# A change to a kernel

A Trainium2 kernel in raw Bass. Each change is traced through the code before it is run; then its result is given, and at the end why.

## The inputs

From the reference program:

~~~python
D_MODEL = 1024
BATCH = 1
SEQ = 512
DEPTH = 2
DEC_BATCH = 8
DEC_SEQ = 4
PAST_LEN = 2048
PAGE_SIZE = 128
HEAD_DIM = 64
NSA_W = D_MODEL // 2
GM_W = D_MODEL // 4
POOL_W = D_MODEL // 4
MIX_W = NSA_W + GM_W + POOL_W
N_HEADS = NSA_W // HEAD_DIM
N_KV_HEADS = 2
GROUP = N_HEADS // N_KV_HEADS
CMP_STRIDE = 16
CMP_LEN = 2 * CMP_STRIDE
CMP_HID = HEAD_DIM
SLC_BLOCK = 64
SLC_TOPK = 16
WINDOW = 512
WIN_QB = 128
SLC_QC = 32
FORCE_SCORE = 1.0e4
ROPE_THETA = 10000.0
SCALE = HEAD_DIM ** -0.5
GM_HEADS = GM_W // HEAD_DIM
GM_CHUNK = 128
POOL_GROUPS = 4
POOL_GW = POOL_W // POOL_GROUPS
POOL_WINDOWS = (2, 4, 8, 16)
POOL_HIST = max(POOL_WINDOWS) - 1
D_FF = 256 * ((8 * D_MODEL // 3 + 255) // 256)
ALPHA = (2 * DEPTH) ** 0.25
BETA = (8 * DEPTH) ** -0.25
LN_EPS = 1e-5
Q_W = N_HEADS * HEAD_DIM
KV_W = 2 * N_KV_HEADS * HEAD_DIM
GATE_W = 3 * N_HEADS
N_IN = SPLITS[-1] + POOL_W
kernel_name = 'nsa_gmlp_pool_hybrid_step'
~~~

The reference program's inputs, by name, type and shape:

~~~text
x_prompt: float32 [1, 512, 1024]
x_sample: float32 [8, 4, 1024]
cache_kv_cmp: float32 [2, 160, 128, 2, 2, 64]
cache_kv_slc: float32 [2, 160, 128, 2, 2, 64]
state_kv_win: float32 [2, 8, 512, 2, 2, 64]
state_pool: float32 [2, 8, 15, 256]
page_table: int32 [8, 16]
ln_g: float32 [2, 3, 1024]
ln_b: float32 [2, 3, 1024]
ffn_w_in: float32 [2, 2, 1024, 5632]
ffn_w_out: float32 [2, 2, 2816, 1024]
w_in: float32 [2, 1024, 2072]
w_o: float32 [2, 1024, 1024]
cmp_pe: float32 [2, 2, 32, 64]
cmp_w1: float32 [2, 2, 32, 64, 64]
cmp_w2: float32 [2, 2, 64, 64]
gm_ln_g: float32 [2, 256]
gm_ln_b: float32 [2, 256]
gm_ws: float32 [2, 4, 128, 128]
gm_b: float32 [2, 4, 128]
pool_w: float32 [2, 4, 64, 64]
pool_scale: float32 [2, 256]
~~~

## The kernel

This version passes the check below. Parts that the changes do not touch are left out, as marked.

~~~python
import numpy as np
import concourse.bass as bass
from concourse import mybir
from contextlib import ExitStack
F32 = mybir.dt.float32
FR = mybir.dt.float32r
BF16 = mybir.dt.bfloat16
I32 = mybir.dt.int32
ACT = mybir.ActivationFunctionType
ALU = mybir.AluOpType
X = mybir.AxisListType.X
ds = bass.ds
P = 128
DEPTH, D, DFF = 2, 1024, 2816
TP, B, TS = 512, 8, 4
NS = B * TS
T = TP + NS
TH = T // 2
KD, KF = D // P, DFF // P
# ... lines 20 to 23 left out
CW, NCH = 352, 6
PJW = CW * NCH
C_KV, C_GT, C_U, C_V, C_P = 512, 1280, 1304, 1560, 1816
NT = TP // P
ROWS = [P] * NT + [NS]
# ... lines 29 to 46 left out
NC_S, NC_P = PAST // 16 - 1, TP // 16 - 1
NTOP = 13
WINS = (2, 4, 8, 16)
NWI, NWO, NCR = 50, 22, 18
NW0 = NWI // 2 - 2
# ... lines 52 to 57 stand in the diff
_at = 0
for _n, _w in (("cos", 5 * 32), ("sin", 5 * 32), ("ident", P), ("ones", P), ("cadd", 4 * 31),
               ("wadd", TS), ("nadd", 2 * NS), ("headm", 24), ("selmap", 32), ("band", 4 * 143), ("band0", 4 * 16),
               ("bandh", 4 * 32), ("bandn", 4 * 32), ("tril", P), ("trils", 32), ("idx", 30), ("eps", 1)):
    CONST[_n] = (_at, _w)
# ... lines 63 to 66 left out
for _n, _w in (("ln", 48), ("gmgb", 512), ("ws", 512), ("gmb", 4), ("wss", 128), ("gmbs", 4), ("pw", 256),
# ... lines 68 to 71 left out
def at(l, per_layer, n):
    return l * per_layer + n
def loads_0(l, s):
    return at(l, NW0, s // 2 + 1 - (s > 2) - (s > KF + 8))
def tile_of(u):
    return NT - 1 - u // 16
def step(l, steps, name):
    return at(l, len(steps), steps.index(name) + 1)
def build(nc, x_in, wi, wo, cmp_t, slc_k, slc_v, win_k, win_v, win_rows, hist_rows, table, par, consts, tri,
# ... lines 81 to 83 left out
    sem = lambda n: ctx.enter_context(nc.semaphore(n))
    with ctx:
        x = sb("x", [P, KD, T])
        N_R, N_Q, N_K, N_C = KD * T, 4 * TP, 2 * TP, 2 * 4096
        at_m = -(-nc.sbuf_base // 32) * 32
        N_KC, N_VC = B * NC_S, B * P
        AT_KC = N_R + N_Q + N_K + N_C + P - NS
        M = sb("M", [P, AT_KC + max(N_KC + N_VC, 4 * T)])
# ... lines 92 to 97 left out
        H = sb("H", [P, KF * T])
# ... lines 99 to 101 left out
        XS = N_R + N_Q + N_K + N_C - 2 * KD * T
        kcT = M[:, AT_KC:AT_KC + N_KC].rearrange("p (b n) -> p b n", b=B)
        vc = M[:, AT_KC + N_KC:AT_KC + N_KC + N_VC].rearrange("p (b n) -> p b n", b=B)
        over = nc.alloc_sbuf_tensor_at
        wi_hi = over("wi_hi", [P, 2, 16, P], FR, offset=at_m)
        wo_hi = [over("wo_hi%d" % p, [P, KF * P], FR, offset=at_m + 4 * (XS - (p + 1) * KF * P)) for p in range(2)]
        KH = (4, 6, KF)
        h_hi = [over("h_hi%d" % n, [P, b - a, T], FR, offset=at_m + 4 * o)
                for n, (a, b, o) in enumerate(((0, KH[0], AT_KC), (KH[0], KH[1], 0), (KH[1], KH[2], XS)))]
        h_lo = over("h_lo", [P, KF, T], FR, offset=at_h)
# ... lines 112 to 117 stand in the diff
        xs_flat = over("xs", [P, 2 * KD * T + P - NS], FR, offset=at_m + 4 * XS)
        xs = xs_flat[:, 0:2 * KD * T].rearrange("p (a k t) -> p a k t", a=2, k=KD)
        Qblk = sb("Qblk", [P, B, 2, TS, 4])
        hidb = sb("hidb", [HD, 4, 2, P])
        Z = sb("Z", [P, 3264])
# ... lines 123 to 128 left out
        PS = ctx.enter_context(nc.psum_tensor("PS", [P, 8, 512], F32))
        cat = R[:, :].rearrange("p (k t) -> p k t", k=KD)
        h = H[:, :].rearrange("p (k t) -> p k t", k=KF)
        pj = H[:, 0:5 * PJW].rearrange("p (t c) -> p t c", t=5)
# ... lines 133 to 136 left out
        sil = Z[:, 0:2 * T].rearrange("p (a h t) -> p a h t", a=2, h=2)
        sq = Z[:, 0:T]
        mu, rs = Z[:, 2 * T:3 * T], Z[:, 3 * T:4 * T]
        ysum, qsum = Z[:, 4 * T:5 * T], Z[:, 5 * T:6 * T]
        WOF = WO[:, :, :].rearrange("p a n -> p (a n)")
        pbuf = WOF[:, 0:3 * TP].rearrange("p (a n) -> p a n", a=3)
# ... lines 143 to 146 left out
        ptbuf = WOF[:, 3 * TP:7 * TP].rearrange("p (a c n) -> p a c n", a=2, c=NT)
# ... lines 148 to 168 left out
        pooled = Z[:, 0:2 * T].rearrange("p (a t) -> p a t", a=2)
# ... lines 170 to 192 left out
        wi_done, wo_done, cr_freed = sem("wi_done"), sem("wo_done"), sem("cr_freed")
        sil_ready, gu_freed = sem("sil_ready"), sem("gu_freed")
        y_ready, y_added, sq_ready = sem("y_ready"), sem("y_added"), sem("sq_ready")
        sums_ready, stats_ready, var_ready, std_ready = (sem("sums_ready"), sem("stats_ready"), sem("var_ready"),
# ... lines 197 to 202 stand in the diff
        pe_ready, peb_ready = sem("pe_ready"), sem("peb_ready")
        cm_ready, cm_freed, hp_ready, hid_ready = sem("cm_ready"), sem("cm_freed"), sem("hp_ready"), sem("hid_ready")
        w2_ready, kc_ready = sem("w2_ready"), sem("kc_ready")
        sm_pe, sm_dve, sm_act, sm_toact = sem("sm_pe"), sem("sm_dve"), sem("sm_act"), sem("sm_toact")
# ... lines 207 to 223 left out
        x_split, first_split = sem("x_split"), sem("first_split")
        half_ready, hi_ready, wo_early = sem("half_ready"), sem("hi_ready"), sem("wo_early")
        waited = sem("waited")
        def own(eng):
            eng.sem_inc(waited, 1)
        block = ctx.enter_context(nc.Block())
        @block.sync
        def _(sp):
            def load_wi(l, s, p):
                sp.wait_ge(wi_done, at(l, NWI, s + 1))
                sp.dma_start(WI[:, p, :, :], wi[ds(l * NWI + s, 1), :, :].rearrange("o p (k n) -> p (o k) n", k=16)
                             ).then_inc(wi_full[p], 16)
            def load_third(l, s):
                sp.dma_start(third_raw, wi[ds(l * NWI + s, 1), :, :].rearrange("o p (k n) -> p (o k) n", k=16)
                             ).then_inc(third_full, 16)
            def load_wo(l, s, p):
                sp.wait_ge(wo_done, at(l, NWO, s + 1))
                sp.dma_start(WO[:, p, :], wo[ds(l * NWO + s, 1), :, :].rearrange("o p n -> p (o n)")
# ... lines 242 to 267 left out
            sp.dma_start(x[:, :, TH:T], x_in[:, :, TH:T]).then_inc(x_late, 16)
# ... lines 269 to 275 left out
            with sp.Fori(0, DEPTH) as l:
# ... lines 277 to 293 left out
                sp.wait_ge(wo_done, at(l, NWO, KD + NCH + 2))
# ... lines 295 to 319 left out
                for n in range(2):
                    sp.dma_start(WO[:, 1, n * HALF:(n + 1) * HALF],
                                 wo[ds(l * NWO + NWO - 1, 1), :, n * HALF:(n + 1) * HALF].rearrange("o p n -> p (o n)")
# ... lines 323 to 328 left out
            for a in range(2):
                sp.wait_ge(x_ready, NX * DEPTH - 2 * KD + KD * (a + 1) + 1)
# ... lines 331 to 336 left out
        def _(pool):
# ... lines 338 to 340 left out
            pool.drain()
            nc.gpsimd.tensor_tensor(xs_flat[:, 2 * KD * T:2 * KD * T + P - NS], pad, pad, ALU.subtract)
            pool.drain().then_inc(set_up, 1)
            def low_wo(n, p):
                pool.wait_ge(wo_rounded, n)
                nc.gpsimd.tensor_tensor(wo_lo[:, p, :], WO[:, p, :], wo_hi[p][:, :].bitcast(F32),
                                        ALU.subtract).then_inc(wo_split, 1)
            def load_groups(l, first, src, a):
                for h in range(2):
                    pool.wait_ge(cr_freed, at(l, NCR, first + 1 + 2 * a + h))
                    own(pool)
                    with pool.Fori(2, 4) as j:
                        pages = nc.values_load_multi_w_load_instructions(
                            pt_sb[0:1, ds(4 * NPG * a + NPG * j + LOT * h, LOT)], engines=[mybir.EngineType.Pool],
                            min_val=0, max_val=NPHYS - 1)[1]
                        for n, page in enumerate(pages):
                            pool.dma_start(CR[:, h, ds((LOT * j + n) * P, P)],
                                           src[ds(l * NPHYS + page, 1), :, :].rearrange("o p n -> p (o n)")
                                           ).then_inc(cr_late[h], 16)
            pool.wait_ge(tab_loaded, 16)
            own(pool)
            with pool.Fori(0, DEPTH) as l:
# ... lines 363 to 372 stand in the diff
                lw = lambda t, n: t[ds(l, 1)].rearrange(n)
                pool.dma_start(lw(o_pool_p, "o s n -> (o s) n"), pj[P - 15:P, NT - 1, C_P:C_P + 256]).then_inc(stored, 16)
                load_groups(l, B, slc_k, 0)
                ops = lw(o_pool_s, "o b s n -> (o b) s n")
                pool.dma_start(ops[:, 0:11, :], lw(hist_rows, "o b s n -> (o b) s n")[:, 4:15, :]).then_inc(stored, 16)
                pool.dma_start(lw(o_pool_s, "o b s n -> (o b) s n")[:, 11:15, :],
                               pj[0:NS, NT, C_P:C_P + 256]).then_inc(stored, 16)
# ... lines 380 to 383 left out
                for i, (op, os) in enumerate(((o_cmp_p, o_cmp_s), (o_slc_p, o_slc_s), (o_win_p, None))):
                    c0 = C_KV + 256 * i
                    pool.dma_start(op[ds(l, 1)].rearrange("o (t p) n -> p (o t) n", p=P),
                                   pj[:, 0:NT, c0:c0 + 256]).then_inc(stored, 16)
                    if os is not None:
                        pool.dma_start(lw(os, "o s n -> (o s) n"), pj[0:NS, NT, c0:c0 + 256]).then_inc(stored, 16)
                    else:
                        pool.dma_start(ows[:, 508:512, :], pj[0:NS, NT, c0:c0 + 256]).then_inc(stored, 16)
                pool.wait_ge(gv_ready, at(l, 1, 1))
                own(pool)
                pool.dma_start(lw(o_gv, "o s n -> (o s) n"), pj[0:NS, NT, C_V:C_V + 256]).then_inc(stored, 16)
# ... lines 395 to 401 left out
                low_wo(at(l, NWR, NCH + 1), 0)
                with pool.Fori(1, KD // 2 - 1) as i:
                    for p in range(2):
                        low_wo(at(l, NWR, NCH + p + 1) + 2 * i, p)
# ... lines 406 to 408 left out
        def _(pe):
            def mm(out, lhsT, rhs, start, stop):
                return nc.tensor.matmul(out, lhsT, rhs, start=start, stop=stop, skip_group_check=True)
            def three(out, ws, xk, first, last):
# ... lines 413 to 415 left out
            def half(l, p, a, ws, x_at=None, between=None):
                for k in range(KD):
                    if x_at is not None:
                        pe.wait_ge(x_split, at(l, NX, x_at + KD * a + k + 1))
# ... lines 420 to 427 left out
            def first_half(l, f, x_at, between=None):
                pe.wait_ge(first_split, at(l, 2, f + 1))
                pe.wait_ge(gu_freed, at(l, 44, 22 * f + 1))
                own(pe)
                half(l, 0, 0, w_first, x_at, between)
            def ffn_in(l, f, x_at):
                def item(n, p, low=None):
                    ws = (wi_hi[:, p, :, :], wi_lo[:, p, :, :] if low is None else low)
                    pe.wait_ge(wi_split, at(l, 2 * (KF - 1), (KF - 1) * f) + n)
                    pe.wait_ge(gu_freed, at(l, 44, 22 * f + 1) + n)
# ... lines 438 to 448 left out
                pe.wait_ge(gu_freed, at(l, 44, 22 * f + 2))
# ... lines 450 to 459 left out
            def ffn_out_3(l, bo):
# ... lines 461 to 468 left out
                def begin(i, p, halves=False, first=False):
                    if first and p == 0:
                        pe.wait_ge(wo_split, at(l, NWR - 3, NCH - 2 + 1))
                    elif first:
                        pe.wait_ge(wo_early, at(l, 3, 3))
                    elif not halves:
                        pe.wait_ge(wo_split, at(l, NWR - 3, NCH - 2 + p) + 2 * i)
                    pe.wait_ge(y_added, at(l, NY, y0 + p + 1) + 2 * i)
# ... lines 477 to 485 left out
                def last_pair():
# ... lines 487 to 497 left out
                    pe.drain().then_inc(wo_done, 2)
# ... lines 499 to 504 left out
            def ffn_out(l, f, bo, beside):
                y0 = Y_AT[0]
                pe.wait_ge(gu_freed, at(l, 44, 22 * (f + 1) + 2))
                own(pe)
                def product(p, k, a):
                    return mm(PS[:, 2 * p + a, 0:TH], WO[:, p, k * P:(k + 1) * P],
                              h[:, k, a * TH:(a + 1) * TH], k == 0, k == KF - 1)
                def begin(i, p):
                    pe.wait_ge(wo_full[p], 16 * (at(l, NWO // 2 - p, bo // 2 + 1) + i))
                    pe.wait_ge(y_added, at(l, NY, y0 + p + 1) + 2 * i)
                    own(pe)
                def item(i, p, first=False):
# ... lines 517 to 519 left out
                    for k in range(KF):
                        for a in range(2):
                            last = product(p, k, a)
# ... lines 523 to 526 left out
                def last_item(i, p):
                    begin(i, p)
                    beside(i, p, 0)
                    for a in range(2):
                        for k in range(KF):
                            last = product(p, k, a)
# ... lines 533 to 537 left out
                    pe.drain().then_inc(wo_done, 1)
# ... lines 539 to 542 left out
                        item(i, p)
                item(KD // 2 - 1, 0)
                last_item(KD // 2 - 1, 1)
            def ln_stats(l, s, a):
                pe.wait_ge(sums_ready, at(l, 6, 2 * s + a + 1))
# ... lines 548 to 554 stand in the diff
                                 k == 0, k == KD - 1)
                def chunk(i, p, first=False):
                    if first:
                        pe.wait_ge(wo_early, at(l, 3, 2))
# ... lines 559 to 573 stand in the diff
                            last = product(0, t, k)
                            if k == KD - 1:
# ... lines 576 to 588 stand in the diff
                    pe.wait_ge(tr_freed, at(l, 10, u + 1))
                    if u >= 8:
                        own(pe)
                    bank = PS[:, 5 + u % 2, :]
                    if u < 8:
                        for t in range(NT):
                            if u < 4:
                                src = pj[:, t, u * P:(u + 1) * P]
                            else:
                                c0 = (C_KV + 256, C_KV + 512, C_KV, C_KV + 128)[u - 4]
                                src = pj[:, t, c0:c0 + P]
                            last = nc.tensor.transpose(bank[:, t * P:(t + 1) * P], src, ident)
                    elif u == 8:
                        for g in range(4):
                            last = nc.tensor.transpose(bank[:, g * NS:(g + 1) * NS], pj[0:NS, NT, g * P:(g + 1) * P],
                                                       ident[0:NS, 0:NS])
                    else:
                        for i in range(2):
                            last = nc.tensor.transpose(bank[:, i * NS:(i + 1) * NS],
                                                       pj[0:NS, NT, C_KV + 256 * (i + 1):C_KV + 256 * (i + 1) + P],
                                                       ident[0:NS, 0:NS])
                    last.then_inc(tr_ready, 1)
            def hidden(v, prompt=False):
                for j in range(8):
                    for kv in range(2 if prompt else 1):
# ... lines 614 to 620 left out
                        last = mm(out, w1[:, 8 * (v % 2) + j, :], src, j == 0 and kv == 0, j == 7)
                last.then_inc(cm_ready, 1)
            def compressed(base, v, n):
                c, hb = v % 2, hidb[:, 2 + v % 2, :, :]
                pe.wait_ge(hid_ready, base + v + 2)
                pe.wait_ge(kc_ready, base + v + 1)
# ... lines 627 to 633 left out
            def compress_pe(l):
                pe.wait_ge(wi_full[0], 16 * loads_0(l, KF))
                pe.wait_ge(par_loaded, 16 * at(l, 1, 1))
                pe.wait_ge(gu_freed, at(l, 44, 22 + 2))
# ... lines 638 to 645 left out
            def compress_beside(l):
                def beside(i, p, after):
# ... lines 648 to 650 left out
                    for v in (2 * p, 2 * p + 1):
                        if after:
                            compressed(base, v, NC_S)
                        else:
                            pe.wait_ge(cm_freed, base + v + 1)
                            hidden(v)
                    if not after:
                        pe.drain().then_inc(cr_freed, 1)
                return beside
            def compress_prompt(l):
                base = at(l, 18, 16)
                pe.wait_ge(tr_freed, at(l, 10, 10 + 2))
                for v in range(2):
                    pe.wait_ge(cm_freed, base + v + 1)
# ... lines 665 to 702 left out
            def win_scores(l):
# ... lines 704 to 715 left out
                pe.drain().then_inc(cr_freed, 1)
# ... lines 717 to 726 left out
            def win_values(l):
# ... lines 728 to 739 left out
                pe.drain().then_inc(cr_freed, 1)
            def slc_scores(l, n):
# ... lines 742 to 754 left out
                pe.drain().then_inc(cr_freed, 1)
# ... lines 756 to 770 left out
            def slc_values(l, n):
# ... lines 772 to 785 left out
                pe.drain().then_inc(cr_freed, 1)
# ... lines 787 to 792 left out
            def give_back(l):
                pe.wait_ge(sm_dve, step(l, DVE_STEPS, "outputs_taken"))
                pe.wait_ge(o_freed, at(l, 16, 16))
                pe.drain().then_inc(wi_done, 2)
            def prompt_compressed(l):
                pe.wait_ge(kc_ready, at(l, 18, 18 + 2))
# ... lines 799 to 823 left out
            def prompt_attention(l, pieces):
                def unit(u):
                    return tile_of(u), u // 4 % 4, u // 2 % 2, u % 2
                def scores(u):
# ... lines 828 to 833 left out
                    mm(PS[:, u % 2, n - P:n], TRI[:, 1, :], TRI[:, 0, :], False, True).then_inc(sc_ready, 1)
# ... lines 835 to 916 left out
            def mixer_out(l):
# ... lines 918 to 920 left out
                def begin(n, q):
                    pe.wait_ge(y_added, at(l, NY, Y_AT[1] + 2 * n + q + 1))
                    own(pe)
                for n in range(KD // 2 - 1):
# ... lines 925 to 933 left out
                    pe.drain().then_inc(wi_done, 1)
# ... lines 935 to 945 left out
                pe.drain().then_inc(wi_done, 1)
# ... lines 947 to 988 left out
        def _(act):
            def af(out, in_, func, **kw):
                return nc.scalar.activation(out, in_, func, **kw)
            def round_wi(l, bi, p, i):
                act.wait_ge(wi_full[p], 16 * ((at(l, NWI // 2, bi // 2 + 1) if p else loads_0(l, bi + 4) - 2) + i))
                af(wi_hi[:, p, :, :], WI[:, p, :, :], ACT.Copy).then_inc(wi_rounded, 1)
            def round_wo(l, bo, p, i):
                act.wait_ge(wo_full[p], 16 * (at(l, NWO // 2 - p, bo // 2 + 1) + i))
                af(wo_hi[p][:, :], WO[:, p, :], ACT.Copy).then_inc(wo_rounded, 1)
            def round_first(l, bi):
                act.wait_ge(wi_full[0], 16 * loads_0(l, bi))
                af(wi_first[:, :, :], WI[:, 0, :, :], ACT.Copy).then_inc(wi_rounded, 1)
            def round_third(l, f):
                act.wait_ge(third_full, 16 * at(l, 2, f + 1))
                af(wi_hi[:, 0, :, :], third_raw, ACT.Copy).then_inc(wi_rounded, 1)
            def ffn_in(l, f, bi):
                def silu(i, p):
                    act.wait_ge(wi_done, at(l, NWI, (KF + 6) * f + p + 3) + 2 * i)
                    act.wait_ge(gu_freed, at(l, 44, 22 * f + p + 1) + 2 * i)
                    af(sil[:, p, :, :], PS[:, 4 * p:4 * p + 2, 0:TH], ACT.Silu).then_inc(sil_ready, 1)
# ... lines 1009 to 1021 left out
            def round_pair(l, k):
                n = (k >= KH[0]) + (k >= KH[1])
                o = k - (0, KH[0], KH[1])[n]
                act.wait_ge(gu_freed, at(l, 44, KF + k + 2 + 2))
                af(h_hi[n][:, o:o + 2, :], h[:, k:k + 2, :], ACT.Copy).then_inc(h_rounded, 1)
# ... lines 1027 to 1031 left out
            def round_wm(l, n):
                act.wait_ge(wi_full[n % 2], 16 * (at(l, NWI // 2, (KF + 2) // 2 + 1 + n // 2) if n % 2
                                                  else loads_0(l, KF + 2 + n)))
                af(wm_hi[:, n % 2, :, :], WI[:, n % 2, :, :], ACT.Copy).then_inc(wm_rounded, 1)
            def mixer_out(l):
                for k in range(KD):
                    act.wait_ge(ct_done, at(l, 3, min(max(k - 2, 1), 3)))
                    af(xs[:, 0, k, :], cat[:, k, :], ACT.Copy).then_inc(cat_rounded, 1)
                round_wm(l, 1)
                for k in range(KD - 2):
                    act.wait_ge(y_added, at(l, NY, Y_AT[1] + k + 3))
                    af(sq, x[:, k, :], ACT.Square).then_inc(sq_ready, 1)
                    if k in (1, 3):
                        round_wm(l, k // 2 + 2)
            def square_half(l, s, n, k, a):
                act.wait_ge(y_added, at(l, NY, Y_AT[s] + n + 3))
                af(sq[:, a * TH:(a + 1) * TH], x[:, k, a * TH:(a + 1) * TH], ACT.Square).then_inc(sq_ready, 1)
            def squares_3(l):
                def square(i, p):
                    act.wait_ge(y_added, at(l, NY, Y_AT[2] + p + 3) + 2 * i)
                    af(sq, x[:, ds(2 * i + p, 1), :].rearrange("p o t -> p (o t)"), ACT.Square).then_inc(sq_ready, 1)
# ... lines 1053 to 1059 left out
                for n in range(2):
                    act.wait_ge(end_full[n], 16 * at(l, 1, 1))
                    s = slice(n * HALF, (n + 1) * HALF)
                    af(wo_hi[1][:, s], WO[:, 1, s], ACT.Copy).then_inc(end_rounded, 1)
            def squares(l, beside):
                def square(i, p):
                    beside(i, p)
                    act.wait_ge(y_added, at(l, NY, Y_AT[0] + p + 3) + 2 * i)
                    af(sq, x[:, ds(2 * i + p, 1), :].rearrange("p o t -> p (o t)"), ACT.Square).then_inc(sq_ready, 1)
# ... lines 1069 to 1073 left out
            def deviation(l, s, a):
                act.wait_ge(var_ready, at(l, 6, 2 * s + a + 1))
                r = rs[:, a * TH:(a + 1) * TH]
                af(r, r, ACT.Sqrt, bias=cst("eps")).then_inc(std_ready, 1)
                act.wait_ge(par_loaded, 16 * at(l, 1, 1))
            def rounded(l, s, a, k):
                act.wait_ge(xn_ready, at(l, NX, 2 * KD * s + KD * a + k + 1))
                sl = slice(a * TH, (a + 1) * TH)
                af(xs[:, 0, k, sl], x[:, k, sl], ACT.Identity, bias=lnp[:, s, 1, k:k + 1]).then_inc(hi_ready, 1)
            def shifted(l, s, a, k):
                act.wait_ge(x_split, at(l, NX, 2 * KD * (s + 1) + KD * a + k + 1))
                xk = x[:, k, a * TH:(a + 1) * TH]
                af(xk, xk, ACT.Identity, bias=lnp[:, s, 1, k:k + 1]).then_inc(x_ready, 1)
            def ln(l, s):
# ... lines 1088 to 1123 left out
                if s == 1:
                    round_third(l, 1)
                for k in range(3, KD):
                    shifted(l, s, 1, k)
                if s == 2:
# ... lines 1129 to 1138 stand in the diff
                        take(i, p)
# ... lines 1140 to 1145 stand in the diff
                for r, ts in ((P, slice(0, NT)), (NS, slice(NT, 5))):
                    last = af(pj[0:r, ts, C_U:C_U + 512], pj[0:r, ts, C_U:C_U + 512], ACT.Gelu_apprx_tanh)
                last.then_inc(acts_done, 1)
            def gelu(base, v, n):
                act.wait_ge(hp_ready, base + v + 1)
                act.wait_ge(w2_ready, base + v + 1)
                af(hidb[:, 2 + v % 2, :, 0:n], hidb[:, 0, :, 0:n], ACT.Gelu_apprx_tanh,
                   bias=peb[:, v % 2:v % 2 + 1]).then_inc(hid_ready, 1)
            def compress_pe(l):
                act.wait_ge(pe_ready, at(l, 1, 1))
                af(peb[:, :], PS[0:HD, 7, 0:2], ACT.Copy)
                act.drain().then_inc(peb_ready, 1)
# ... lines 1158 to 1162 left out
            def cmp_exp(l):
                act.wait_ge(sm_toact, step(l, TO_ACT_STEPS, "cmp_maxima"))
                for a in range(2):
                    last = af(cmp_p[:, a, 0:NC_S], PS[:, 5, a * P:a * P + NC_S], ACT.Exp, bias=neg_max[:, 0, a:a + 1],
                              accum_out=row_sum[:, 0, a:a + 1])
                last.then_inc(sm_act, 1)
            def win_exp(l):
                act.wait_ge(sm_toact, step(l, TO_ACT_STEPS, "win_maxima"))
                for a in range(2):
                    last = af(win_p[:, a, :], win_p[:, a, :], ACT.Exp, bias=neg_max[:, 1, a:a + 1],
                              accum_out=row_sum[:, 1, a:a + 1])
                last.then_inc(sm_act, 1)
            def slc_exp(l, a):
                act.wait_ge(sm_toact, step(l, TO_ACT_STEPS, "slc_maxima_%d" % a))
                af(slc_p[:, a, :], slc_p[:, a, :], ACT.Exp, bias=neg_max[:, 2, a:a + 1],
                   accum_out=row_sum[:, 2, a:a + 1]).then_inc(sm_act, 1)
            def win_columns(l):
                act.wait_ge(sm_pe, step(l, PE_STEPS, "win_turned"))
                for a in range(2):
                    af(win_pT[:, a, :, :], PS[:, 6 + a, :].rearrange("p (c n) -> p c n", c=NW), ACT.Copy)
                af(new_pT[:, 0, :, :], PS[0:NS, 5, 0:256].rearrange("p (a n) -> p a n", a=2), ACT.Copy).then_inc(sm_act, 1)
            def new_columns(l):
                act.wait_ge(sm_pe, step(l, PE_STEPS, "new_turned"))
                af(new_pT[:, 1, :, :], PS[0:NS, 5, 0:256].rearrange("p (a n) -> p a n", a=2), ACT.Copy).then_inc(sm_act, 1)
            def slc_columns(l, n):
                act.wait_ge(sm_pe, step(l, PE_STEPS, "slc_turned_%d" % n))
                af(WI[:, n // 4, n % 4 * 4:n % 4 * 4 + 4, :], PS[:, 6 + n % 2, :].rearrange("p (c n) -> p c n", c=4),
                   ACT.Copy).then_inc(sm_act, 1)
            def key_scores(l, n):
                a, h = n // 2, n % 2
                for q in range(2):
                    act.wait_ge(sk_ready, at(l, 8, 2 * n + q + 1))
                    k0 = (LOT * h + 4 * q) * P
                    af(slc_p[:, a, k0:k0 + 512], PS[:, 6 + q, :], ACT.Copy).then_inc(sk_freed, 1)
            def prompt_compressed(l):
                act.wait_ge(sm_toact, step(l, TO_ACT_STEPS, "cp_scores"))
                af(cp_rows, cp_rows, ACT.Exp).then_inc(sm_act, 1)
                key_scores(l, 0)
            def prompt_attention(l, pieces):
                def turned(u):
# ... lines 1203 to 1207 left out
                    af(ptbuf[:, w % 2, 0:t + 1, u % 2 * P:(u % 2 + 1) * P],
                       PS[:, 2 + u % 2, 0:n].rearrange("p (c n) -> p c n", n=P), ACT.Copy).then_inc(ptc_ready, 1)
# ... lines 1210 to 1221 left out
            def pooling(l):
# ... lines 1223 to 1230 left out
                act.drain()
# ... lines 1232 to 1234 left out
            for a in range(2):
                act.wait_ge((x_loaded, x_late)[a], 16)
                for k in range(KD):
                    sl = slice(a * TH, (a + 1) * TH)
                    af(xs[:, 0, k, sl], x[:, k, sl], ACT.Copy).then_inc(hi_ready, 1)
# ... lines 1240 to 1243 left out
            with act.Fori(0, DEPTH) as l:
# ... lines 1245 to 1251 left out
                af(grs, gmv[:, :, 1], ACT.Sqrt, bias=cst("eps")).then_inc(gstd_ready, 1)
# ... lines 1253 to 1274 left out
        def _(dve):
            V = nc.vector
            def settle():
                dve.drain()
            def tt(out, a, b, op):
                return V.tensor_tensor(out, a, b, op)
# ... lines 1281 to 1291 left out
            def ffn_in(l, f):
                def product(i, p):
                    dve.wait_ge(sil_ready, at(l, 44, 22 * f + p + 1) + 2 * i)
                    V.scalar_tensor_tensor(h[:, ds(2 * i + p, 1), :].rearrange("p o (a t) -> p (o a) t", a=2),
                                           sil[:, p, :, :], 0.5, PS[:, 4 * p + 2:4 * p + 4, 0:TH],
                                           ALU.mult, ALU.mult).then_inc(gu_freed, 1)
# ... lines 1298 to 1315 left out
            def low_h(l):
                for k in range(KH[1], KF, 2):
                    low_pair(l, k)
                dve.wait_ge(wo_rounded, at(l, NWR, NCH + 2))
                tt(wo_lo[:, 1, :], WO[:, 1, :], wo_hi[1][:, :].bitcast(F32), ALU.subtract).then_inc(wo_early, 1)
            def add_y(l, s, beside=None):
# ... lines 1322 to 1324 left out
                dve.wait_ge(x_ready, at(l, NX, 2 * KD * s + 1))
                own(dve)
                def whole(i, p):
# ... lines 1328 to 1331 left out
                    else:
                        dve.wait_ge(wo_done, at(l, NWO, (KD + NCH) * (s // 2) + p + 3) + 2 * i)
# ... lines 1334 to 1337 left out
                    dve.drain().then_inc(y_added, 1)
# ... lines 1339 to 1350 left out
            def add_half(l, s, a, n, after=None):
# ... lines 1352 to 1356 left out
                dve.drain().then_inc(y_added, 1)
# ... lines 1358 to 1362 left out
                if n == len(chunks) - 1:
                    dve.drain().then_inc(sums_ready, 1)
# ... lines 1365 to 1376 left out
            def normalise(l, s, a, beside):
# ... lines 1378 to 1381 left out
                def low(k):
                    dve.wait_ge(hi_ready, at(l, NX, 2 * KD * (s + 1) + KD * a + k + 1))
                    V.scalar_tensor_tensor(xs[:, 1, k, sl], x[:, k, sl], lnp[:, s, 1, k:k + 1],
                                           xs[:, 0, k, sl].bitcast(F32), ALU.add, ALU.subtract).then_inc(x_split, 1)
# ... lines 1386 to 1390 left out
                for k in range(KD + 2):
# ... lines 1392 to 1398 left out
                    if 3 <= k < KD - 1:
                        settle()
                    if k in beside:
                        beside[k]()
            def ln(l, s, after=None):
                dve.wait_ge(par_loaded, 16 * at(l, 1, 1))
                if s == 0:
                    dve.wait_ge(wo_rounded, at(l, NWR, 1))
                    tt(wo_lo[:, 0, :], WO[:, 0, :], wo_hi[0][:, :].bitcast(F32), ALU.subtract).then_inc(wo_early, 1)
# ... lines 1408 to 1413 left out
                    tt(wo_lo[:, 1, :], WO[:, 1, :], wo_hi[1][:, :].bitcast(F32), ALU.subtract).then_inc(wo_early, 1)
# ... lines 1415 to 1424 left out
                if s == 2:
                    for n in range(2):
                        dve.wait_ge(end_rounded, at(l, 2, n + 1))
                        c = slice(n * HALF, (n + 1) * HALF)
                        tt(wo_lo[:, 1, c], WO[:, 1, c], wo_hi[1][:, c].bitcast(F32), ALU.subtract).then_inc(end_split, 1)
                    add_half(l, 2, 0, 0)
                    add_half(l, 2, 0, 1)
                    variance(l, 2, 0)
                    normalise(l, 2, 0, {5: lambda: add_half(l, 2, 1, 0)})
                    low_first(at(l, 2 * KF, 2 * KF + 1))
                    add_half(l, 2, 1, 1)
                    variance(l, 2, 1)
# ... lines 1437 to 1446 stand in the diff
                          for i in range(3)]
                    parts = [(q, 0, 8)] + [(ks[i], 512 + P * i, 2) for i in range(3)]
                    if t:
                        settle()
# ... lines 1451 to 1455 left out
                    settle()
                    for src, o, n in parts:
                        a = ta[:, o:o + n * HD].rearrange("p (n a d) -> p n a d", n=n, a=2)
                        b = tb[:, o:o + n * HD].rearrange("p (n a d) -> p n a d", n=n, a=2)
# ... lines 1460 to 1465 stand in the diff
                wss = prm("wss", NS).rearrange("p (h t) -> p h t", h=4)
                for hh in range(4):
                    tt(ws[:, hh, :], ws[:, hh, :], cst("tril"), ALU.mult)
                    tt(wss[:, hh, :], wss[:, hh, :], cst("trils", NS), ALU.mult)
                dve.wait_ge(acts_done, at(l, 1, 1))
                for t in range(5):
                    V.bn_stats(gst[0:ROWS[t], t, :], pj[0:ROWS[t], t, C_V:C_V + 256])
                settle()
                for t in range(5):
                    V.bn_aggr(gmv[0:ROWS[t], t, :], gst[0:ROWS[t], t, :])
                settle()
# ... lines 1477 to 1479 left out
                settle()
                for t in range(5):
                    r = ROWS[t]
                    v = pj[0:r, t, C_V:C_V + 256]
                    V.tensor_scalar(v, v, gmv[0:r, t, 0:1], grs[0:r, t:t + 1], ALU.subtract, ALU.mult)
                settle()
                for op, o in ((ALU.mult, 0), (ALU.add, 256)):
                    for t in range(5):
                        r = ROWS[t]
                        v = pj[0:r, t, C_V:C_V + 256]
                        tt(v, v, prm("gmgb", r)[:, o:o + 256], op)
                    settle()
                dve.sem_inc(gv_ready, 1)
            def rows_to_cols(l):
                for u in range(10):
# ... lines 1495 to 1514 left out
                    last.then_inc(tr_freed, 1)
            def hidden_sum(base, v, n, pages):
# ... lines 1517 to 1526 left out
                dve.drain().then_inc(cm_freed, 1)
                tt(hidb[:, 0, :, 0:n - 1], hidb[:, 0, :, 0:n - 1], hidb[:, 1, :, 1:n], ALU.add)\
                    .then_inc(hp_ready, 1)
            def compressed(base, v, n, b):
# ... lines 1531 to 1539 left out
                last.then_inc(kc_ready, 1)
# ... lines 1541 to 1561 left out
            def add_rows(br):
# ... lines 1563 to 1565 left out
                dve.drain().then_inc(sm_dve, 1)
            def cmp_maxima(l):
# ... lines 1568 to 1570 left out
                dve.drain().then_inc(sm_toact, 1)
# ... lines 1572 to 1580 left out
            def cmp_take(l):
# ... lines 1582 to 1590 left out
                dve.drain().then_inc(sm_dve, 1)
# ... lines 1592 to 1612 left out
            def mask(l):
# ... lines 1614 to 1616 left out
                dve.drain().then_inc(sm_dve, 1)
            def win_rows(l):
# ... lines 1619 to 1625 left out
                dve.drain().then_inc(sm_dve, 1)
                for a in range(2):
                    maxima_of(l, win_p[:, a, :], 1, a)
                dve.drain().then_inc(sm_toact, 1)
# ... lines 1630 to 1634 left out
            def slc_rows(l, a):
# ... lines 1636 to 1641 left out
                dve.drain().then_inc(sm_toact, 1)
# ... lines 1643 to 1647 left out
            def take_outputs(l):
# ... lines 1649 to 1654 left out
                dve.drain().then_inc(sm_dve, 1)
# ... lines 1656 to 1698 left out
            def prompt_attention(l, pieces):
# ... lines 1700 to 1703 left out
                def weights(u):
# ... lines 1705 to 1710 left out
                    V.tensor_scalar(pbuf[:, u % 3, 0:n], pbuf[:, u % 3, 0:n], w8[:, u % 2:u % 2 + 1],
                                    pj[:, t, gt:gt + 1], ALU.mult, ALU.mult).then_inc(weighted, 1)
                def take(i):
                    t, g = NT - 1 - i // 4, i % 4
                    dve.wait_ge(pv_done, at(l, 32, 2 * i + 2))
                    o = pj[:, t, g * P:(g + 1) * P]
                    tt(o, o, PS[:, 4, 0:P], ALU.add)
                    dve.drain().then_inc(o_freed, 1)
# ... lines 1719 to 1727 left out
            def gather_outputs(l):
                for g in range(4):
                    V.tensor_copy(cat[:, g, 0:TP].rearrange("p (t n) -> p t n", t=NT), pj[:, 0:NT, g * P:(g + 1) * P])
            def gating(l):
                for t in range(5):
                    r = ROWS[t]
                    dve.wait_ge(gm_ready, at(l, 5, t + 1))
                    b = (prm("gmb") if t < NT else prm("gmbs", NS)).rearrange("p (h o) -> p h o", o=1)\
                        .to_broadcast([r, 4, HD])
                    tmp = Z[0:r, 1088:1344].rearrange("p (h d) -> p h d", h=4)
                    tt(tmp, PS[0:r, t, 0:256].rearrange("p (h d) -> p h d", h=4), b, ALU.add)
                    settle()
                    u = pj[0:r, t, C_U:C_U + 256]
                    tt(u, u, Z[0:r, 1088:1344], ALU.mult).then_inc(gm_done, 1)
                    settle()
            def pooling(l):
                for g in range(4):
# ... lines 1745 to 1748 left out
                    V.tensor_copy(pooled[0:HD, g % 2, 0:TP], PS[0:HD, bank, :])
                    V.tensor_copy(pooled[0:HD, g % 2, TP:T], PS[0:HD, bank + 1, 0:NS])
                    dve.drain().then_inc(pd_done, 1)
            def turn_rows(l):
                dve.drain().then_inc(ct_done, 1)
                for k in range(2):
                    dve.wait_ge(ct_ready, at(l, 2, k + 1))
# ... lines 1756 to 1762 stand in the diff
            for a in range(2):
                for k in range(KD):
                    sl = slice(a * TH, (a + 1) * TH)
                    dve.wait_ge(hi_ready, 1 + KD * a + k)
                    tt(xs[:, 1, k, sl], x[:, k, sl], xs[:, 0, k, sl].bitcast(F32), ALU.subtract).then_inc(x_split, 1)
# ... lines 1768 to 1771 left out
            with dve.Fori(0, DEPTH) as l:
# ... lines 1773 to 1794 left out
                for k in range(KD):
                    dve.wait_ge(cat_rounded, at(l, KD, k + 1))
                    tt(xs[:, 1, k, :], cat[:, k, :], xs[:, 0, k, :].bitcast(F32), ALU.subtract).then_inc(cat_split, 1)
# ... lines 1798 to 1938 left out
~~~

## The check

Each version is built for the chip and then run in the instruction-level simulator with its race detector on. The run must end, and the outputs must be finite and agree with the reference within bounds. A version can fail by a data race, a semaphore race, a deadlock, NaN or inf, wrong values, a read of memory that it has not written, or a refusal by the build. The simulator fills memory that was never written with NaN and refuses most reads of bytes that still belong to an earlier tile.

## Change 1, to the kernel above

~~~diff
--- before.py
+++ after.py
@@ -52,6 +52,7 @@
 NWR, HALF = NCH + KD - 1, KF // 2 * P
 NY, Y_AT = 29, (0, 9, 19)
 NHF, HF_AT = 10, (0, 2, 6)
+NPJ = NCH * NT
 NX = 3 * 2 * KD
 CR_DMAS = 4 * NPG + 1 + 2 * NPG + 2 * NPG
 CONST = {}
@@ -112,6 +113,7 @@
         wi_lo = over("wi_lo", [P, 2, 16, P], FR, offset=at_wi)
         wm_hi = over("wm_hi", [P, 2, 16, P], FR, offset=at_wo)
         wi_first = over("wi_first", [P, 16, P], FR, offset=at_m + 4 * (XS - KF * P))
+        x_both = over("x_both", [P, KD * 2 * NS + P - 2 * NS], FR, offset=at_m)
         third_raw = WO[:, 0, 0:2048].rearrange("p (k n) -> p k n", k=16)
         third_lo = over("third_lo", [P, 16, P], FR, offset=at_wo)
         wo_lo = over("wo_lo", [P, 2, KF * P], FR, offset=at_wo)
@@ -197,6 +199,8 @@
                                                          sem("std_ready"))
         xn_ready, x_ready = sem("xn_ready"), sem("x_ready")
         pj_ready, pj_freed, acts_done = sem("pj_ready"), sem("pj_freed"), sem("acts_done")
+        both_ready = sem("both_ready")
+        sp_ready, sp_freed = sem("sp_ready"), sem("sp_freed")
         rope_ready, gvar_ready, gstd_ready, gv_ready = (sem("rope_ready"), sem("gvar_ready"), sem("gstd_ready"),
                                                         sem("gv_ready"))
         tr_ready, tr_freed = sem("tr_ready"), sem("tr_freed")
@@ -363,10 +367,20 @@
                 pool.wait_ge(x_ready, at(l, NX, 1))
                 own(pool)
                 pool.dma_start(PR[:, :], par[ds(l, 1), :, :].rearrange("o p n -> p (o n)")).then_inc(par_loaded, 16)
+                pool.wait_ge(x_split, at(l, NX, 4 * KD))
+                own(pool)
+                both = x_both[:, 0:2 * NS * KD].rearrange("p (k a t) -> p k a t", k=KD, a=2)
+                pad_at = 2 * NS * KD
+                nc.gpsimd.tensor_copy(x_both[:, pad_at:pad_at + P - 2 * NS], xs[:, 0, 0, 0:P - 2 * NS].bitcast(F32))
+                for a in range(2):
+                    last = nc.gpsimd.tensor_copy(both[:, :, a, :], xs[:, a, :, TP:T].bitcast(F32))
+                last.then_inc(both_ready, 1)
                 with pool.Fori(0, NCH // 2 - 1) as i:
                     for p in range(2):
                         low_wo(at(l, NWR, p + 3) + 2 * i, p)
-                pool.wait_ge(pj_freed, at(l, 30, 30 + 5))
+                pool.wait_ge(pj_freed, at(l, NPJ, NPJ + NT))
+                own(pool)
+                pool.wait_ge(sp_freed, at(l, NCH, NCH + 1))
                 own(pool)
                 pool.wait_ge(wo_done, at(l, NWO, KD + NCH + 2))
                 own(pool)
@@ -548,7 +562,14 @@
                 for i, src in enumerate((ysum, qsum)):
                     mm(PS[:, 4 + 2 * i + a, 0:TH], ones, src[:, a * TH:(a + 1) * TH], True, True).then_inc(stats_ready, 1)
             def project(l):
+                def sample(p, k):
+                    ws = x_both[:, 2 * NS * k:2 * NS * k + P]
+                    for n, part in enumerate((wo_hi[p], wo_lo[:, p, :])):
+                        r = mm(PS[:, NT, 0:CW], ws, part[:, k * CW:(k + 1) * CW], k == 0 and n == 0, k == KD - 1 and n == 1)
+                    return r
                 def product(p, t, k):
+                    if t == NT:
+                        return sample(p, k)
                     return three(PS[:, t, 0:CW],
                                  [xs_flat[:, o:o + P] for o in (k * T + t * P, (KD + k) * T + t * P)],
                                  [w[:, k * CW:(k + 1) * CW] for w in (wo_hi[p], wo_lo[:, p, :])],
@@ -559,15 +580,19 @@
                     else:
                         pe.wait_ge(wo_split, at(l, NWR - 3, p + 1) + 2 * (i - 1))
                     for t in range(5):
-                        pe.wait_ge(pj_freed, at(l, 30, 5 * p + t + 1) + 10 * i)
+                        if t < NT:
+                            pe.wait_ge(pj_freed, at(l, NPJ, NT * p + t + 1) + 2 * NT * i)
+                        else:
+                            pe.wait_ge(sp_freed, at(l, NCH, p + 1) + 2 * i)
                         for k in range(KD):
                             last = product(p, t, k)
-                        last.then_inc(pj_ready, 1)
+                        last.then_inc(pj_ready if t < NT else sp_ready, 1)
                     pe.drain().then_inc(wo_done, 1)
                 pe.wait_ge(wo_early, at(l, 3, 1))
-                pe.wait_ge(pj_freed, at(l, 30, 5))
+                pe.wait_ge(pj_freed, at(l, NPJ, NT))
+                pe.wait_ge(sp_freed, at(l, NCH, 1))
                 own(pe)
-                for a, tiles in ((0, (0, 1)), (1, (2, 3, 4))):
+                for a, tiles in ((0, (0, 1)), (1, (2, 3))):
                     for k in range(KD):
                         pe.wait_ge(x_split, at(l, NX, 2 * KD + KD * a + k + 1))
                         for t in tiles:
@@ -576,13 +601,18 @@
                                 last.then_inc(pj_ready, 1)
                         if a == 0 and k == 1:
                             ln_stats(l, 0, 1)
+                pe.wait_ge(both_ready, at(l, 1, 1))
+                for k in range(KD):
+                    last = product(0, NT, k)
+                last.then_inc(sp_ready, 1)
                 pe.drain().then_inc(wo_done, 1)
                 chunk(0, 1, True)
                 with pe.Fori(1, NCH // 2) as i:
                     for p in range(2):
                         chunk(i, p)
             def rows_to_cols(l):
-                pe.wait_ge(pj_freed, at(l, 30, 30 + 5))
+                pe.wait_ge(pj_freed, at(l, NPJ, NPJ + NT))
+                pe.wait_ge(sp_freed, at(l, NCH, NCH + 1))
                 pe.wait_ge(rope_ready, at(l, 5, 5))
                 own(pe)
                 for u in range(10):
@@ -1129,10 +1159,9 @@
                     round_third(l, 2)
             def project(l):
                 def take(i, p):
-                    for t in range(5):
-                        r = ROWS[t]
-                        act.wait_ge(pj_ready, at(l, 30, 5 * p + t + 1) + 10 * i)
-                        af(pj[0:r, t, ds(2 * CW * i + CW * p, CW)], PS[0:r, t, 0:CW], ACT.Copy)\
+                    for t in range(NT):
+                        act.wait_ge(pj_ready, at(l, NPJ, NT * p + t + 1) + 2 * NT * i)
+                        af(pj[:, t, ds(2 * CW * i + CW * p, CW)], PS[:, t, 0:CW], ACT.Copy)\
                             .then_inc(pj_freed, 1)
                 with act.Fori(0, NCH // 2 - 1) as i:
                     for p in range(2):
@@ -1140,6 +1169,8 @@
                         round_wo(l, KD, p, i + 1)
                 for p in range(2):
                     take(NCH // 2 - 1, p)
+                act.wait_ge(sp_freed, at(l, NCH, NCH + 1))
+                own(act)
                 act.drain()
                 for r, ts in ((P, slice(0, NT)), (NS, slice(NT, 5))):
                     af(pj[0:r, ts, C_GT:C_GT + 24], pj[0:r, ts, C_GT:C_GT + 24], ACT.Sigmoid)
@@ -1437,10 +1468,22 @@
                     low_wi(l, 2, 1, 1)
                     normalise(l, 2, 1, {})
                     low_third(l, 2)
+            def sample_take(l, c):
+                dve.wait_ge(sp_ready, at(l, NCH, c + 1))
+                o = pj[0:NS, NT, c * CW:(c + 1) * CW]
+                V.tensor_copy(o, PS[NS:2 * NS, NT, 0:CW])
+                settle()
+                tt(o, o, PS[0:NS, NT, 0:CW], ALU.add)
+                dve.drain().then_inc(sp_freed, 1)
             def rope(l):
-                dve.wait_ge(pj_freed, at(l, 30, 5 * -(-C_GT // CW) + 5))
+                nq = -(-C_GT // CW)
+                for c in range(nq):
+                    sample_take(l, c)
+                dve.wait_ge(pj_freed, at(l, NPJ, NT * nq + NT))
                 for t in range(5):
                     r = ROWS[t]
+                    if t == NT:
+                        sample_take(l, nq)
                     ta, tb = Z[0:r, 0:896], Z[0:r, 896:1792]
                     q = pj[0:r, t, 0:512].rearrange("p (n a d) -> p n a d", n=8, a=2)
                     ks = [pj[0:r, t, C_KV + 256 * i:C_KV + 256 * i + P].rearrange("p (n a d) -> p n a d", n=2, a=2)
@@ -1460,6 +1503,8 @@
                         tt(src[:, :, 0, :], a[:, :, 0, :], b[:, :, 1, :], ALU.subtract)
                         last = tt(src[:, :, 1, :], a[:, :, 1, :], b[:, :, 0, :], ALU.add)
                     last.then_inc(rope_ready, 1)
+                for c in range(nq + 1, NCH):
+                    sample_take(l, c)
             def gv_norm(l):
                 dve.wait_ge(par_loaded, 16 * at(l, 1, 1))
                 ws = prm("ws").rearrange("p (h t) -> p h t", h=4)
@@ -1756,7 +1801,7 @@
                     V.tensor_copy(cat[:, 4 + k, 0:TP], PS[:, 2 - 2 * k, :])
                     V.tensor_copy(cat[:, 4 + k, TP:T], PS[:, 3 - 2 * k, 0:NS])
                     dve.drain().then_inc(ct_done, 1)
-            for s, n in ((gu_freed, 2), (y_added, 2), (pj_freed, 5), (tr_freed, 2), (cm_freed, 2), (kc_ready, 2)):
+            for s, n in ((gu_freed, 2), (y_added, 2), (pj_freed, NT), (sp_freed, 1), (tr_freed, 2), (cm_freed, 2), (kc_ready, 2)):
                 dve.sem_inc(s, n)
             dve.wait_ge(set_up, 1)
             own(dve)
~~~

### Trace

1. The hunks, in order.
 - `NPJ = NCH * NT` = 24.
 - `x_both`: float32r, 8·64 + 64 = 576 words per partition, laid at `at_m`.
 - Three new semaphores: `both_ready`, `sp_ready`, `sp_freed`.
 - Pool: waits `x_split`, makes three copies from `xs` into `x_both`, and its `pj_freed` wait is recounted with an `sp_freed` wait added.
 - PE: tile 4 of `project` goes through `sample` into bank 4 and signals `sp_ready`; `rows_to_cols` gets the new waits.
 - ACT: `take` covers tiles 0 to 3; one `sp_freed` wait precedes the sigmoid.
 - DVE: `sample_take` evacuates bank 4 into `pj[0:NS, NT]`, called from `rope`; the initial increments become 4 and 1.

2. Placement of `x_both`. N_R = 4352, N_Q = 2048, N_K = 1024, N_C = 8192, so XS = 15616 − 8704 = 6912. `wo_hi[0]` starts at 6912 − 2816 = 4096 and `wo_hi[1]` at 1280. `x_both` covers words 0 to 575, so neither weight half is touched. It does share bytes with `wi_hi` (0 to 4095) and `h_hi[1]` (offset 0), and apparently with the `R` behind `cat`, whose definition is left out.

3. Could Pool overwrite `wi_hi` while PE still reads it? Pool waits `x_split` at l·48 + 32. The prologue gives 16 increments and LN 0 gives 16 through `low(k)`, the last being 16 + 8 + 7 + 1 = 32. LN 0 needs all of `ffn_out`, which follows `ffn_in` on PE. For layer 1 the target is 80 = 48 + 32, likewise its own LN 0. The earlier reads are ordered.

4. Who could overwrite `x_both` before PE finishes? The printed later writers are `round_third(l, 1)`, in LN 1, and `cat` in `gather_outputs`, after attention. Both follow the last sample matmul through `sp_ready` and `sp_freed`. Other writers of `R` in the omitted lines cannot be examined.

5. Are all stationary columns written? Each `ws` takes 128 columns from 64k. For k = 0 that is 0 to 127: hi of k 0, lo of k 0, then the pair of k 1. For k = 7 it is 448 to 575, and 512 to 575 is the pad that Pool fills from `xs[:, 0, 0, 0:64]`. The unwanted products land in partitions 64 to 127 of bank 4, which nobody reads. No unwritten word enters the array.

6. Shapes and operands. `both[:, :, a, :]` is [128, 8, 32] and `xs[:, a, :, TP:T]` is [128, 8, 32]. GpSimd touches SBUF only. Outputs are float32r, as for Pool's `wo_lo`. `last.then_inc(both_ready, 1)` sits on the third copy only. The Trainium skill's GPSIMD page says an instruction completes when all eight cores are done, and each core takes instructions in turn on its own partitions, so the third completion follows each core's share of the first two. There is no read across cores.

7. Arithmetic. Rows 0 to 31 of bank 4 hold hi·(w_hi + w_lo), rows 32 to 63 hold lo·(w_hi + w_lo). `start` is true only at k = 0, n = 0. `sample_take` copies rows 32:64 to `o`, settles, and adds rows 0:32. That is the earlier three-product sum plus the tiny lo·lo term. The add has one PSUM and one SBUF input, which is within VectorE's limit of one PSUM tensor.

8. Counts for `pj_freed`, starting at 4. Chunk 0 waits 4. Chunk 1, tile 0 waits 4 + 1 = 5, met after ACT frees tile 0 of chunk 0. Chunk 3 (i = 1, p = 1), tile 2: 4 + 3 + 8 = 15 = 4 + 8 + 3. Chunk 5, tile 3: 4 + 4 + 16 = 24 = 4 + 16 + 4. Final waits use 28 = 4 + 24. Layer 1 adds 24. ACT's `pj_ready` targets run 1 to 24, and PE signals tiles 0, 1, 2, 3 in that order in the first chunk too.

9. Counts for `sp_freed`, starting at 1. Chunk 0 waits 1, chunk 1 waits 2, chunk 5 waits 2 + 4 = 6, the ends wait 7 = 1 + 6. `sp_ready` rises by one per chunk and `sample_take(c)` waits c + 1. Layer 1 adds 6 to each. Bank 4 has one writer and one reader in strict alternation.

10. Removed order: ACT used to wait for tile 4's `pj_ready`, so PE had finished the chunk before `round_wo` rewrote `wo_hi[p]`. Now ACT waits only for tile 3 while the sample still reads `wo_hi[p]`. Is anything left? `round_wo(l, KD, p, i + 1)` waits `wo_full[p]` for slot s = KD + 2(i + 1) + p. `load_wo` issues it after `wo_done` reaches s + 1. DVE's `add_y` waits 3 for item 0, so the start value is 2, and s + 1 means items 0 to s − 2 have drained. Item s − 2 is exactly the chunk in question, and `pe.drain().then_inc(wo_done, 1)` follows its sample. The write is ordered by the load. `low_wo` follows `wo_rounded`, so `wo_lo` is covered too.

11. Deadlock? PE now depends on DVE during the projection. nq = ceil(1280/352) = 4. DVE takes samples 0 to 3, then waits `pj_freed` 20 = 4 + 16, chunks 0 to 3 from ACT, none needing more DVE work. PE may enter chunk 4 meanwhile; its sample waits 5, met by take 3. At t = 4 DVE takes chunk 4, and chunk 5 after `rope`. ACT waits 7 only after its own last take. Pool waits LN 0 before `low_wo`, which the first PE chunk does not need. The cycle does not form, although the omitted DVE lines between LN 0 and `rope` are unseen.

12. Bank 4 around the projection. `ln_stats(l, 0, 1)` inside chunk 0 uses banks 5 and 7. Statistics for a = 0 use bank 4 and were read by DVE before x_split. The sample's first write comes after `both_ready`, hence after them. Later users come after `rows_to_cols`, which waits `sp_freed` 7. ACT reads banks 0 to 3 while DVE reads 4, so no bank is shared.

13. Readers of `pj` tile 4. `rope` needs columns below 1152, inside chunks 0 to 3 (to 1407). ACT's sigmoid and GELU wait for all six takes; Pool's stores wait 7; PE waits 7 and `rope_ready`. Every take ends in a drain that carries the increment.

14. Weighing. No fault was established. The riskiest new access is the sample's read of `wo_hi[p]` after ACT stops waiting for tile 4; `sp.wait_ge(wo_done, at(l, NWO, s + 1))` closes it. Residual risk lies in omitted lines: uses of `R` and DVE's order before `rope`. The forecast is a pass.

Verdict before the run: it passes the check (chance of passing: 82 in 100).

### Result

The version passed the check. It also gave the right result on a Trainium2 chip.

## Why change 1 passed

A near version read memory that it had not written, or went out of bounds:

~~~text
RuntimeError: Attempt to read data for sbuf tensor x_both_59 (id: 21) accessed memory that's potentially conflicting with
  - wi_hi_49 (line 107, 
~~~

From that version to this one:

~~~diff
--- before.py
+++ after.py
@@ -371,4 +371,6 @@
                 own(pool)
                 both = x_both[:, 0:2 * NS * KD].rearrange("p (k a t) -> p k a t", k=KD, a=2)
+                pad_at = 2 * NS * KD
+                nc.gpsimd.tensor_copy(x_both[:, pad_at:pad_at + P - 2 * NS], xs[:, 0, 0, 0:P - 2 * NS].bitcast(F32))
                 for a in range(2):
                     last = nc.gpsimd.tensor_copy(both[:, :, a, :], xs[:, a, :, TP:T].bitcast(F32))
~~~

The riskiest place is the end of `x_both`. `sample` reads `ws = x_both[:, 2 * NS * k:2 * NS * k + P]`, 128 columns in steps of 64. At k = 7 that is words 448 to 575, while the `for a in range(2)` copies fill only 8 · 64 = 512 words. The added copy of `xs[:, 0, 0, 0:P - 2 * NS]` fills words 512 to 575, so every word of the last stationary operand is written under the name `x_both` before `both_ready` rises.

The near version differs only in those two added lines. Its message says a read of `x_both` met memory potentially conflicting with `wi_hi`. Both tensors start at `at_m`, and `wi_hi` spans 4096 words, so the unfilled 64 words were still its own. The rule, that most reads must not meet bytes belonging to another tensor, comes from the check's description and the message. The read is likely the k = 7 matmul, since only that one passes word 511.

The pad's products land in partitions 64 to 127 of bank 4. `sample_take` reads `PS[NS:2 * NS, NT, 0:CW]` and `PS[0:NS, NT, 0:CW]`, partitions 0 to 63, so the pad's value never reaches an output. The order holds because one queue issues all three copies and the last one carries `then_inc(both_ready, 1)`; PE waits on it before its first sample.

The trace in hindsight. Step 5 decided it: it followed the k = 7 operand to words 448 to 575 and found the pad copy that fills 512 to 575, exactly what the near version lacked.

Step 4 is false in "The printed later writers are `round_third(l, 1)`, in LN 1, and `cat`". `round_pair` also writes `h_hi[1]`, laid at offset 0, and `round_wi` writes `wi_hi`; both are printed and belong to feed-forward work after the projection.

The other counts hold on recounting: offsets 4096 and 1280, `pj_freed` 28, `sp_freed` 7, nq = 4. Step 10 rests on where `load_wo` is called, which is left out; steps 4 and 11 name their own unseen lines. The result settles those doubts for the runs made.

To carry over. When a matmul operand is a fixed-width window stepped through a smaller packed buffer laid over another tensor, check that the last window's tail is written under the new name, even if its products are never read.
